# Two-layer mixer of gated pooling, two windowed attentions and layer norm

A Trainium2 kernel in raw Bass, and a series of changes to it. Each change is traced through the code, then its result is given.

The kernel runs four steps, two layers of two 512-row halves, on all five engine queues with hand-written semaphores. The sync queue streams weight units through a four-slot ring: the scalar engine copies each into `wh`, GPSIMD subtracts to form `wl`, and the PE forms each product with three matmuls so that high and low parts together keep precision. In each step a loop over four pairs makes the pooled branch and the relative-bias attention, a loop over eight tiles makes the rotary attention with sinks, and an output loop projects the mixed tiles and adds the scaled residual. The vector engine handles maxima, normalisation, gating, rotation and layer norm, and `V_` makes it wait for its own `dve` count where one instruction reads what another wrote. Layer norm of one step is finished inside the pair loop of the next, through DRAM scratch.

## The inputs

The reference program's inputs, by name, type and shape:

~~~text
x: float32 [1, 1024, 2048]
w_in: float32 [2, 2048, 5376]
a_group_w: float32 [2, 4, 128, 128]
a_scale: float32 [2, 512]
b_sinks: float32 [2, 16]
c_rel_bias: float32 [2, 8, 257]
w_out: float32 [2, 2048, 2048]
ln_gain: float32 [2, 2048]
ln_bias: float32 [2, 2048]
~~~

## The kernel

This version passes the check below. Parts that the changes do not touch are left out, as marked.

~~~python
from contextlib import ExitStack
import numpy as np
import concourse.bass as bass
from concourse import mybir
F32 = mybir.dt.float32
F32R = mybir.dt.float32r
ALU = mybir.AluOpType
ACT = mybir.ActivationFunctionType
AX = mybir.AxisListType.X
ds = bass.ds
P = 128
D = 2048
SEQ = 1024
DEPTH = 2
HALF = 512
STEPS = DEPTH * (SEQ // HALF)
KT = D // P
HD = 64
A_WIDTH = D // 4
A_GROUPS = 4
WINDOWS = (2, 4, 8, 16)
B_WIDTH = D // 2
B_HEADS = B_WIDTH // HD
B_TILES = B_HEADS // 2
C_WIDTH = D - A_WIDTH - B_WIDTH
C_PAIRS = C_WIDTH // P
CHUNK = 64
C_KEYS = 640
NEAR = 256
MAX_REL = 128
ROPE_DIM = HD // 4
ROPE_THETA = 500000.0
SCALE = float(HD) ** -0.5
ALPHA = (2.0 * DEPTH) ** 0.25
LN_EPS = 1e-5
NEG_INF = -1e30
QT = HALF // P
UNIT = 512
RING = 4
AHEAD = 3
U_C = 24
U_KV = 8
U_B = 8
U_N = 16
# ... lines 45 to 47 left out
U_STEP = O0 + 4 * U_N
MIX_A, MIX_B, MIX_C = 0, A_GROUPS, A_GROUPS + B_TILES
MIX_ORDER = list(range(MIX_B)) + list(range(MIX_C, KT)) + list(range(MIX_B, MIX_C))
MIXES = 2 * C_PAIRS + B_TILES
ROTS = 1 + B_TILES
QS = C_PAIRS + ROTS
TZ = 384
SWAP = [i + 8 if i < 8 else i - 8 if i < 16 else i for i in range(32)]
def build(nc, x, wall, a_gw, a_scale, sinks, rel_rev, ln_gain, ln_bias, rope_cos, rope_sin,
          pool_coef, pool_inv, out):
    with ExitStack() as ctx:
        def sb(name, shape, dt=F32):
            return ctx.enter_context(nc.sbuf_tensor(name, shape, dt))
        def psum(name, shape):
            return ctx.enter_context(nc.psum_tensor(name, shape, F32))
        def sem(name):
            return ctx.enter_context(nc.semaphore(name))
        x1 = nc.dram_tensor("x1_scratch", (SEQ, D), F32, kind="Internal").ap()
        res_d = nc.dram_tensor("res_scratch", (4, P, QT, 512), F32, kind="Internal").ap()
        hist_d = nc.dram_tensor("hist_scratch", (C_PAIRS, P, 4, 512), F32, kind="Internal").ap()
        tz_d = nc.dram_tensor("bias_rows_scratch", (DEPTH * 8, P * TZ), F32, kind="Internal").ap()
# ... lines 69 to 117 left out
        cq_h, cq_l = (m[:, MIX_B + 4, :] for m in (mixh, mixl))
        ya_h, ya_l = (m[:, MIX_B + 5, :] for m in (mixh, mixl))
        acc = [psum("acc0", [P, 512]), psum("acc1", [P, 512])]
        sc = [psum("sc0", [P, 1024]), psum("sc1", [P, 1024])]
        pv = psum("pv", [P, 1024])
        pv4 = pv[:, :].rearrange("p (j h q) -> p j h q", j=QT, h=2)
        even_banks = [acc[0][:, :], acc[1][:, :], sc[0][:, 0:512], sc[0][:, 512:1024]]
        odd_banks = [sc[1][:, 0:512], sc[1][:, 512:1024], pv[:, 0:512], pv[:, 512:1024]]
        w_raw = [sem(f"w_raw{i}") for i in range(RING)]
        w_hi = sem("w_hi")
        w_lo = sem("w_lo")
        w_used = sem("w_used")
        vn_full = sem("vn_full")
# ... lines 131 to 188 left out
        ln_ok = sem("ln_ok")
        ln_out = sem("ln_out")
        tzr_in = sem("tzr_in")
        tzr_ok = sem("tzr_ok")
        tz_out = sem("tz_out")
        hist_mv = sem("hist_mv")
        sp_step = sem("sp_step")
        dve = sem("dve_step")
        def layer(it):
            return it // 2
        def half(it):
            return it % 2
        def x_rows(it):
            src = x if layer(it) == 0 else x1
            return src[half(it) * HALF:(half(it) + 1) * HALF, :]
        def unit(it, r):
            return r + it * U_STEP
        block = ctx.enter_context(nc.Block())
        @block.sync
        def _(sp):
            sp.sem_inc(res_out, 16)
            def wait_alone(semaphore, value):
                sp.wait_ge(semaphore, value)
                sp.sem_inc(sp_step, 1)
            def load_unit(it, r, slot):
                sp.wait_ge(w_lo, unit(it, r) + 1)
                sp.dma_start(raw[:, slot, :], wall[layer(it), ds(r, 1)].rearrange("o p n -> (o p) n")
                             ).then_inc(w_raw[slot], 16)
            def load_ln(it, n):
                sp.wait_ge(res_out, 64 * (it + 1) + 16)
                sp.dma_start(res[:], res_d[ds(n, 1)].rearrange("o p t n -> (o p) t n")).then_inc(ln_in, 16)
                for slot, v in enumerate((ln_gain, ln_bias)):
                    sp.dma_start(prob[:, slot, 0:512], v[layer(it), ds(n, 1), :].to_broadcast([P, 512])
                                 ).then_inc(ln_in, 16)
            def store_ln(it, n):
                wait_alone(ln_ok, n + (4 * it + 1))
                dst = (x1 if layer(it) == 0 else out)[half(it) * HALF:(half(it) + 1) * HALF, :]
                sp.dma_start(dst.rearrange("(t p) (c n) -> c p t n", p=P, n=512)[ds(n, 1)]
                             .rearrange("o p t n -> (o p) t n"), res[:]).then_inc(ln_out, 16)
                wait_alone(ln_out, n * 16 + (64 * it + 16))
            for g in range(2):
                sp.dma_start(prob[:, g, 0:512], x[0:P, g * 512:(g + 1) * 512]).then_inc(xin[g], 16)
            for r in range(RING):
                load_unit(0, r, r)
            sp.dma_start(tmp[0:DEPTH * 8, 127:127 + 257], rel_rev).then_inc(tzr_in, 16)
            sp.dma_start(coef[:], pool_coef).then_inc(const_in, 16)
# ... lines 235 to 248 left out
            for it in range(STEPS):
                with sp.Fori(0, C_PAIRS) as p:
                    for s in range(U_C):
                        if s == 4:
                            sp.wait_ge(gwl_ok, p + (C_PAIRS * it + 1))
                            sp.dma_start(gw[:], a_gw[layer(it), ds(p, 1)].rearrange("o c d -> (o c) d")
                                         ).then_inc(gw_in, 16)
                        if s == 9 and half(it):
                            sp.wait_ge(w_used, unit(it, p * U_C) + (1 + RING))
                            for n, m in enumerate((mixh, mixl)):
                                sp.dma_start(m[:, MIX_B:MIX_B + 3:2, :].bitcast(F32),
                                             hist_d[ds(p, 1), :, 2 * n:2 * n + 2, :].rearrange("o p a n -> (o p) a n")
                                             ).then_inc(hist_in, 16)
                        if s == 10:
                            sp.wait_ge(bias_ok, p + (C_PAIRS * it + 1))
# ... lines 264 to 268 left out
                        if s == 12 and it:
                            sp.wait_ge(w_used, unit(it, p * U_C) + (1 + RING))
                            load_ln(it - 1, p)
                        if s == 22 and it:
                            store_ln(it - 1, p)
                        if s == 23 and not half(it):
                            wait_alone(k_ok, p + (C_PAIRS * it + 1))
                            wait_alone(v_ok, p + ((C_PAIRS + 1) * it + 1))
                            for n, m in enumerate((mixh, mixl)):
                                sp.dma_start(hist_d[ds(p, 1), :, 2 * n:2 * n + 2, :].rearrange("o p a n -> (o p) a n"),
                                             m[:, MIX_B + 1:MIX_B + 4:2, :].bitcast(F32)).then_inc(hist_out, 16)
                        if it == 0:
                            load_unit(it, p * U_C + (s + RING), s % RING)
                        else:
                            load_unit(it, p * U_C + s, s % RING)
                for s in range(U_KV):
                    if it or s >= RING:
                        load_unit(it, KV0 + s, s % RING)
                sp.wait_ge(cs_max, 8 * C_PAIRS * (it + 1))
                sp.dma_start(brope[:, 0, :], rope_cos[half(it)]).then_inc(rope_in, 16)
                sp.dma_start(brope[:, 1, :], rope_sin[half(it)]).then_inc(rope_in, 16)
                with sp.Fori(0, B_TILES) as i:
                    for s in range(U_B):
                        load_unit(it, i * U_B + (B0 + s), s % RING)
                with sp.Fori(0, 2) as m:
                    for s in range(2 * U_N):
                        load_unit(it, m * (2 * U_N) + (O0 + s), s % RING)
# ... lines 296 to 304 left out
                        if s in (14, 30):
                            n = 2 * m + s // 16
                            sp.wait_ge(res_out, n * 16 + (64 * it + 16))
                            src = x_rows(it).rearrange("(t p) (c n) -> c p t n", p=P, n=512)
                            sp.dma_start(res[:], src[ds(n, 1)].rearrange("o p t n -> (o p) t n")).then_inc(res_in, 16)
            for r in range(AHEAD):
                sp.wait_ge(w_lo, STEPS * U_STEP + r + 1)
# ... lines 312 to 316 left out
        def _(pe):
            def mm(o, lhsT, rhs, start, stop):
                return nc.tensor.matmul(o, lhsT, rhs, start=start, stop=stop)
            pe.sem_inc(w_used, RING)
            def project(it, r, q, bank, slot):
                pe.wait_ge(w_lo, unit(it, r) + (1 + RING))
                for kk in range(4):
                    k = 4 * q + kk
                    hi, lo = (w[:, slot, kk * P:(kk + 1) * P] for w in (wh, wl))
                    mm(bank, hi, xh[:, k, :], k == 0, False)
                    mm(bank, hi, xl[:, k, :], False, False)
                    last = mm(bank, lo, xh[:, k, :], False, k == KT - 1)
                last.then_inc(w_used, 1)
            def transpose_x(g, bank):
                for b in range(4):
                    last = nc.tensor.transpose(bank[:, b * P:(b + 1) * P], prob[:, g % 2, b * P:(b + 1) * P], ident[:])
                last.then_inc(tr_full, 1)
            def transpose_values(bank):
                for b in range(QT):
                    last = nc.tensor.transpose(bank[:, b * P:(b + 1) * P], tmp[:, b * P:(b + 1) * P], ident[:])
                last.then_inc(vn_full, 1)
# ... lines 338 to 351 left out
            def c_transpose(it, p, j):
                c0 = 0 if half(it) else 512 - P * j
                for h in range(2):
                    pe.wait_ge(cs_prob, p * 8 + (8 * C_PAIRS * it + 2 * j + h + 1))
                    for b in range(c0 // P, 5):
                        cs = slice(b * P, (b + 1) * P)
                        last = nc.tensor.transpose(sc[h][:, cs], prob[:, h, cs], ident[:])
                    last.then_inc(ct_full, 1)
            def attend(region, values, blocks):
                n = 3 * len(blocks)
                i = 0
                for vb, pb in blocks:
                    for v, pt in ((values[0], pth), (values[0], ptl), (values[1], pth)):
                        last = mm(region, v[:, vb, :], pt[:, pb, :, :].rearrange("p h q -> p (h q)"), i == 0, i == n - 1)
                        i += 1
                return last
            def c_attend(it, p, j):
                if j == 0:
                    pe.wait_ge(prod_ok, p * 2 + (MIXES * it + 2))
                pe.wait_ge(ct_lo, p * 8 + (8 * C_PAIRS * it + 2 * j + 2 + 2))
                v0 = 0 if half(it) else 4 - j
                attend(pv[:, 256 * j:256 * (j + 1)], (cv_h, cv_l), [(j + v, v) for v in range(v0, 5)]
                       ).then_inc(c_pv, 1)
            def b_scores(it, i):
                pe.wait_ge(bq_ok, i + ((B_TILES + 1) * it + 2))
                pe.wait_ge(bt_lo, i * 4 + (4 * B_TILES * it + 4))
                for jj in range(2):
                    for h in range(2):
                        rows = slice(HD * h, HD * (h + 1))
                        for t in range(2):
                            j = 2 * jj + t
                            c0 = HD if half(it) == 0 and j == 0 else 0
                            o = sc[h][:, 512 * jj + 192 * t + c0:512 * jj + 192 * (t + 1)]
                            qs, ks = slice(P * j, P * (j + 1)), slice(P * j + HD + c0, P * j + 2 * P)
                            mm(o, bqh[rows, qs], bkh[rows, ks], True, False)
                            mm(o, bqh[rows, qs], bkl[rows, ks], False, False)
                            last = mm(o, bql[rows, qs], bkh[rows, ks], False, True)
                        last.then_inc(bs_full, 1)
            def b_transpose(it, i, jj):
                for h in range(2):
                    pe.wait_ge(bs_prob, i * 4 + (4 * B_TILES * it + 2 * jj + h + 1))
                    for t in range(2):
                        for b in range(2):
                            if half(it) == 0 and jj == t == b == 0:
                                continue
                            c = 256 * t + P * b
                            last = nc.tensor.transpose(sc[h][:, 512 * jj + c:512 * jj + c + P], prob[:, h, c:c + P], ident[:])
                    last.then_inc(bt_full, 1)
            def b_attend(it, i, jj):
                if jj == 0:
                    pe.wait_ge(prod_ok, i + (MIXES * it + 2 * C_PAIRS + 2))
                pe.wait_ge(bt_lo, i * 4 + (4 * B_TILES * it + 2 * jj + 2 + 4))
                for t in range(2):
                    j = 2 * jj + t
                    bs = [1] if half(it) == 0 and j == 0 else [0, 1]
                    last = attend(pv[:, 256 * j:256 * (j + 1)], (bvh, bvl), [(j + b, 2 * t + b) for b in bs])
                last.then_inc(b_pv, 1)
# ... lines 409 to 414 left out
            for it in range(STEPS):
# ... lines 416 to 418 left out
                with pe.Fori(0, C_PAIRS) as p:
                    def quarter(s, bank):
                        project(it, p * U_C + s, s % 4, acc[bank][:, :], s % RING)
                    pe.wait_ge(prod_ok, p * 2 + (MIXES * it + 1))
                    for s in range(0, 4):
                        quarter(s, 0)
                    pe.wait_ge(gate_ok, p * 2 + (MIXES * it + 1))
                    for s in range(4, 8):
                        quarter(s, 1)
# ... lines 428 to 432 left out
                    for s in range(10, 12):
                        quarter(s, 0)
                    pe.wait_ge(v_ok, p + ((C_PAIRS + 1) * it + 1))
                    for s in range(12, 16):
                        quarter(s, 1)
                    pe.wait_ge(k_ok, p + (C_PAIRS * it + 1))
                    quarter(16, 0)
                    pe.wait_ge(q_ok, p + (C_PAIRS * it + 1))
# ... lines 441 to 454 left out
                    c_transpose(it, p, 2)
                    pe.wait_ge(gate_ok, p * 2 + (MIXES * it + 2))
                    pe.wait_ge(ayl_ok, p + (C_PAIRS * it + 1))
                    pe.wait_ge(gwl_ok, p + (C_PAIRS * it + 2))
                    mm(acc[0][:, :], gwh[:], ya_h, True, False)
                    mm(acc[0][:, :], gwh[:], ya_l, False, False)
                    mm(acc[0][:, :], gwl[:], ya_h, False, True).then_inc(a_full, 1)
                    quarter(22, 1)
                    c_scores(it, p, 3)
# ... lines 464 to 466 left out
                    c_attend(it, p, 3)
                pe.wait_ge(prod_ok, MIXES * it + 2 * C_PAIRS - 1 + 2)
                for s in range(4):
                    project(it, KV0 + s, s, acc[0][:, :], s % RING)
                pe.wait_ge(gate_ok, MIXES * it + 2 * C_PAIRS + 1)
                for s in range(4):
                    project(it, KV0 + 4 + s, s, acc[1][:, :], s % RING)
                pe.wait_ge(rope_raw, ROTS * it + 1)
                for s in range(4):
                    project(it, B0 + s, s, acc[0][:, :], s % RING)
                    if s == 1:
                        pe.wait_ge(vt_ok, (C_PAIRS + 1) * (it + 1))
                        transpose_values(acc[1])
                pe.wait_ge(v_ok, (C_PAIRS + 1) * (it + 1))
                for s in range(4):
                    project(it, B0 + 4 + s, s, acc[1][:, :], s % RING)
                with pe.Fori(1, B_TILES) as i:
                    def quarter(s):
                        project(it, i * U_B + (B0 + s), s % 4, acc[s // 4][:, :], s % RING)
                    pe.wait_ge(rope_raw, i + (ROTS * it + 1))
                    quarter(0)
                    b_scores(it, i - 1)
                    quarter(1)
                    quarter(2)
                    b_transpose(it, i - 1, 0)
                    quarter(3)
                    b_attend(it, i - 1, 0)
                    pe.wait_ge(gate_ok, i + (MIXES * it + 2 * C_PAIRS + 1))
                    quarter(4)
                    b_transpose(it, i - 1, 1)
                    quarter(5)
                    b_attend(it, i - 1, 1)
                    quarter(6)
                    quarter(7)
                b_scores(it, B_TILES - 1)
                for jj in range(2):
                    b_transpose(it, B_TILES - 1, jj)
                    b_attend(it, B_TILES - 1, jj)
                pe.wait_ge(rope_raw, ROTS * (it + 1))
                pe.wait_ge(gate_ok, MIXES * (it + 1) + 1)
                pe.wait_ge(bt_lo, 4 * B_TILES * (it + 1) + 4)
                pe.wait_ge(mixl_ok, 16 * it + 16)
                with pe.Fori(0, 2) as m:
                    for n in range(2):
                        banks = (even_banks, odd_banks)[n]
                        if n and it + 1 < STEPS:
                            pe.wait_ge(xl_ok, m * 8 + (16 * (it + 1) + 8))
                        if n:
                            pe.wait_ge(prod_ok, MIXES * (it + 1) + 2)
                        for k in range(KT):
                            u = n * U_N + k
                            pe.wait_ge(w_lo, unit(it, m * (2 * U_N) + (O0 + u)) + (1 + RING))
                            if k == KT - 1:
                                pe.wait_ge(mixl_ok, 16 * (it + 1) + 1)
                            for t in range(QT):
                                if k == 0:
                                    pe.wait_ge(out_free, m * 8 + (16 * it + 4 * n + t + 1))
                                ts = slice(t * P, (t + 1) * P)
                                kt = MIX_ORDER[k]
                                w_h, w_l = wh[:, u % RING, :], wl[:, u % RING, :]
                                mm(banks[t], mixh[:, kt, ts], w_h, k == 0, False)
                                mm(banks[t], mixh[:, kt, ts], w_l, False, False)
                                last = mm(banks[t], mixl[:, kt, ts], w_h, False, k == KT - 1)
                                if k == KT - 1 and t < QT - 1:
                                    last.then_inc(out_full, 1)
                            last.then_inc(w_used, 1)
                            if n == 0 and k % 2 == 1 and it + 1 < STEPS:
                                gg = k // 2
                                pe.wait_ge(prod_ok, MIXES * (it + 1) + 2)
                                if gg >= 4:
                                    pe.wait_ge(xl_ok, m * 8 + (16 * (it + 1) + gg - 3))
# ... lines 538 to 542 left out
        def _(act):
            def copy(o, i, scale=1.0):
                return nc.scalar.activation(o, i, ACT.Copy, scale=scale)
            def split(it, r, slot):
                u = unit(it, r) + AHEAD
                slot = (slot + AHEAD) % RING
                split_at(u, slot)
            def split_at(u, slot):
                act.wait_ge(w_raw[slot], (u - slot) * (16 // RING) + 16)
                act.wait_ge(w_used, u + 1)
                copy(wh[:, slot, :], raw[:, slot, :]).then_inc(w_hi, 1)
            def used(it, r):
                act.wait_ge(w_used, unit(it, r) + (1 + RING))
            def mix_hi(count, tile):
                act.wait_ge(prod_ok, count + 2)
                copy(mixh[:, ds(tile, 1), :].rearrange("p o n -> p (o n)"), tmp[:]).then_inc(mixh_ok, 1)
            def tanh_gate(bank):
                nc.scalar.activation(tmp[:], acc[bank][:, :], ACT.Tanh, scale=0.5).then_inc(tanh_ok, 1)
            def x_hi(idx, gg, bank, t):
                act.wait_ge(tr_full, idx + 1)
                copy(xh[:, 4 * (gg % 4):4 * (gg % 4) + 4, ds(t * P, P)],
                     bank.rearrange("p (k q) -> p k q", k=4)).then_inc(xh_ok, 1)
# ... lines 565 to 568 left out
            def c_exp(it, p, j):
                c0 = 0 if half(it) else 512 - P * j
                for h in range(2):
                    act.wait_ge(cs_max, p * 8 + (8 * C_PAIRS * it + 2 * j + h + 1))
                    nc.scalar.activation(prob[:, h, c0:C_KEYS], sc[h][:, c0:C_KEYS], ACT.Exp,
                                         bias=nmax[:, h, 0:1], accum_out=psums[:, h, 0:1]).then_inc(cs_exp, 1)
            def c_hi(it, p, j):
                b0 = 0 if half(it) else 4 - j
                for h in range(2):
                    act.wait_ge(ct_full, p * 8 + (8 * C_PAIRS * it + 2 * j + h + 1))
                    copy(pth[:, b0:5, h, :], sc[h][:, b0 * P:5 * P].rearrange("p (b q) -> p b q", q=P)).then_inc(ct_hi, 1)
            def b_exp(it, i, u):
                jj, h = u // 2, u % 2
                act.wait_ge(bs_max, i * 4 + (4 * B_TILES * it + u + 1))
                if jj:
                    act.wait_ge(bt_full, i * 4 + (4 * B_TILES * it + h + 1))
                for t in range(2):
                    nc.scalar.activation(prob[:, h, 256 * t + HD:256 * (t + 1)], sc[h][:, 512 * jj + 192 * t:512 * jj + 192 * (t + 1)],
                                         ACT.Exp, bias=nmax[:, u, t:t + 1], accum_out=psums[:, u, t:t + 1])
                nc.scalar.activation(esink[:, u, :], nmax[:, u, :], ACT.Exp, bias=sink1[:, 0, h:h + 1]).then_inc(bs_exp, 1)
            def b_hi(it, i, u):
                jj, h = u // 2, u % 2
                b0 = 1 if half(it) == 0 and jj == 0 else 0
                act.wait_ge(bt_full, i * 4 + (4 * B_TILES * it + u + 1))
                copy(pth[:, b0:4, h, :], sc[h][:, 512 * jj + b0 * P:512 * (jj + 1)].rearrange("p (b q) -> p b q", q=P)
                     ).then_inc(bt_hi, 1)
            def rope_copy(it, n, scale):
                if isinstance(n, int) and n == 0:
                    act.wait_ge(ayl_ok, C_PAIRS * (it + 1))
                else:
                    act.wait_ge(bq_ok, n + ROTS * it)
                copy(s0[:, 0:HALF], acc[0][:, :], scale).then_inc(rope_raw, 1)
            for it in range(STEPS):
                nb = 16 * it
                with act.Fori(0, C_PAIRS) as p:
                    def slot(s):
                        split(it, p * U_C + s, s % RING)
# ... lines 606 to 673 left out
                used(it, KV0 + 7)
                copy(tmp[:], acc[1][:, :]).then_inc(vt_ok, 1)
                split(it, B0 + 1, 1)
                split(it, B0 + 2, 2)
                act.wait_ge(vn_full, (C_PAIRS + 1) * (it + 1))
                copy(bvh[:, 1:, :], acc[1][:, :].rearrange("p (b c) -> p b c", c=P)).then_inc(vh_ok, 1)
                split(it, B0 + 3, 3)
                split(it, B0 + 4, 0)
# ... lines 682 to 690 left out
                with act.Fori(1, B_TILES) as i:
                    def slot(s):
                        split(it, i * U_B + (B0 + s), s % RING)
# ... lines 694 to 706 left out
                    b_hi(it, i - 1, 2)
                    b_hi(it, i - 1, 3)
                    slot(5)
                    act.wait_ge(rope_ok, i + ((B_TILES + 1) * it + 2))
                    copy(bqh[:], s0[:, 0:HALF]).then_inc(qh_ok, 1)
                    slot(6)
                    mix_hi(i + (nb + 2 * C_PAIRS), i + (MIX_B - 1))
                    slot(7)
                    used(it, i * U_B + (B0 + 7))
                    act.wait_ge(mixl_ok, i + (nb + 2 * C_PAIRS + 1))
                    tanh_gate(1)
                last = B_TILES - 1
                for jj in range(2):
                    b_exp(it, last, 2 * jj)
                    b_exp(it, last, 2 * jj + 1)
                    b_hi(it, last, 2 * jj)
                    b_hi(it, last, 2 * jj + 1)
                mix_hi(nb + 16, MIX_B + last)
                with act.Fori(0, 2) as m:
                    for s in range(2 * U_N):
                        split(it, m * (2 * U_N) + (O0 + s), s % RING)
                        if s < U_N and s % 2 == 1 and it + 1 < STEPS:
                            gg = s // 2
                            x_hi(m * 8 + (16 * (it + 1) + gg), gg, odd_banks[gg % 4], 2 * m + gg // 4)
                        if s % U_N == U_N - 1:
                            n = 2 * m + s // U_N
                            act.wait_ge(res_ok, n * 4 + (16 * it + 4))
                            act.dma_start(res_d[ds(n, 1)].rearrange("o p t n -> (o p) t n"), res[:]).then_inc(res_out, 16)
                act.wait_ge(ln_var, it + 1)
                nc.scalar.activation(sq[:], veps[:], ACT.Sqrt).then_inc(ln_sqrt, 1)
        @block.gpsimd
        def _(pool):
            pool.sem_inc(w_lo, RING)
            nc.gpsimd.memset(ident[:], 0.0).then_inc(ident_ok, 1)
            pool.wait_ge(ident_ok, 1)
            nc.gpsimd.affine_select(out=ident[:], in_=ident[:], compare_op=ALU.not_equal, fill=1.0, base=0,
                                    pattern=[[-1, P]], channel_multiplier=1).then_inc(ident_ok, 1)
            with pool.Fori(0, STEPS * U_STEP, RING) as u:
                for s in range(RING):
                    pool.wait_ge(w_hi, u + (s + 1))
                    pool.wait_ge(w_used, u + (s + 1))
                    nc.gpsimd.tensor_tensor(wl[:, s, :], raw[:, s, :], wh[:, s, :].bitcast(F32), ALU.subtract
                                            ).then_inc(w_lo, 1)
        @block.vector
        def _(dv):
            V = nc.vector
            count = [0, 0]
            def section(value):
                count[0], count[1] = value, 0
            def V_(ins):
                count[1] += 1
                ins.then_inc(dve, 1)
                dv.wait_ge(dve, count[0] + count[1])
# ... lines 760 to 767 left out
            def lo(o, whole, hi):
                return V.tensor_tensor(o, whole, hi.bitcast(F32), ALU.subtract)
            def x_lo(idx, gg, bank, t):
                dv.wait_ge(xh_ok, idx + 1)
                piece = (slice(None), slice(4 * (gg % 4), 4 * (gg % 4) + 4), ds(t * P, P))
                lo(xl[piece], bank.rearrange("p (k q) -> p k q", k=4), xh[piece]).then_inc(xl_ok, 1)
            def gate_ready(n, bank):
                dv.wait_ge(tanh_ok, n)
                V.scalar_tensor_tensor(gate[:], tmp[:], 1.0, acc[bank][:, :], ALU.add, ALU.mult).then_inc(gate_ok, 1)
            def mix_lo(n, tile):
                dv.wait_ge(mixh_ok, n)
                t = mixh[:, ds(tile, 1), :].rearrange("p o n -> p (o n)")
                lo(mixl[:, ds(tile, 1), :].rearrange("p o n -> p (o n)"), tmp[:], t).then_inc(mixl_ok, 1)
            def attention_product(gates):
                dv.wait_ge(gate_ok, gates + 1)
                for h in range(2):
                    rows = slice(HD * h, HD * (h + 1))
                    last = V.scalar_tensor_tensor(tmp[rows, :].rearrange("p (j q) -> p j q", q=P), pv4[rows, :, h, :], 0.5,
                                                  gate[rows, :].rearrange("p (j q) -> p j q", q=P), ALU.mult, ALU.mult)
                last.then_inc(prod_ok, 1)
            def c_max(it, p, j):
                c0 = 0 if half(it) else 512 - P * j
                for h in range(2):
                    s = sc[h]
                    dv.wait_ge(cs_full, p * 8 + (8 * C_PAIRS * it + 2 * j + h + 1))
                    if half(it):
                        V.memset(s[HD:P, 0:CHUNK], NEG_INF)
                    a = max(c0, C_KEYS - NEAR)
                    V_(V.tensor_tensor(s[:, a:C_KEYS], s[:, a:C_KEYS],
                                       brope[:, 1, NEAR * h + a - (C_KEYS - NEAR):NEAR * (h + 1)], ALU.add))
                    V.tensor_reduce(nmax[:, h, 0:1], s[:, c0:C_KEYS], AX, ALU.max, negate=True).then_inc(cs_max, 1)
            def c_normalise(it, p, j):
                c0 = 0 if half(it) else 512 - P * j
                for h in range(2):
                    dv.wait_ge(cs_exp, p * 8 + (8 * C_PAIRS * it + 2 * j + h + 1))
                    V_(V.reciprocal(rinv[:, h, 0:1], psums[:, h, 0:1]))
                    V.tensor_scalar(prob[:, h, c0:C_KEYS], prob[:, h, c0:C_KEYS], rinv[:, h, 0:1], None, ALU.mult
                                    ).then_inc(cs_prob, 1)
            def c_lo(it, p, j):
                b0 = 0 if half(it) else 4 - j
                for h in range(2):
                    dv.wait_ge(ct_hi, p * 8 + (8 * C_PAIRS * it + 2 * j + h + 1))
                    lo(ptl[:, b0:5, h, :], sc[h][:, b0 * P:5 * P].rearrange("p (b q) -> p b q", q=P), pth[:, b0:5, h, :]
                       ).then_inc(ct_lo, 1)
# ... lines 812 to 823 left out
            def b_normalise(it, i, u):
                h = u % 2
                dv.wait_ge(bs_exp, i * 4 + (4 * B_TILES * it + u + 1))
                V_(V.tensor_tensor(mx[:, u, :], psums[:, u, :], esink[:, u, :], ALU.add))
                V_(V.reciprocal(rinv[:, u, :], mx[:, u, :]))
                for t in range(2):
                    cs = slice(256 * t + HD, 256 * (t + 1))
                    last = V.tensor_scalar(prob[:, h, cs], prob[:, h, cs], rinv[:, u, t:t + 1], None, ALU.mult)
                last.then_inc(bs_prob, 1)
            def b_lo(it, i, u):
                jj, h = u // 2, u % 2
                b0 = 1 if half(it) == 0 and jj == 0 else 0
                dv.wait_ge(bt_hi, i * 4 + (4 * B_TILES * it + u + 1))
                lo(ptl[:, b0:4, h, :], sc[h][:, 512 * jj + b0 * P:512 * (jj + 1)].rearrange("p (b q) -> p b q", q=P),
                   pth[:, b0:4, h, :]).then_inc(bt_lo, 1)
            def sinks_of(it, i):
                V_(V.tensor_copy(sink1[:, 0, :], sink_s[:, layer(it), ds(i, 1), :].rearrange("p o h -> p (o h)")))
                V_(V.tensor_scalar(sink1[:, 1, :], sink1[:, 0, :], -1.0, None, ALU.mult))
            def rotate(n):
                dv.wait_ge(rope_raw, n)
                x_, y_ = s0[:, 0:HALF], s1[:, 0:HALF]
                V.tensor_tensor(y_, x_, brope[:, 0, :], ALU.mult)
                V_(V.stream_shuffle(x_, x_, SWAP))
                V_(V.tensor_tensor(x_, x_, brope[:, 1, :], ALU.mult))
                V.tensor_tensor(x_, x_, y_, ALU.add).then_inc(rope_ok, 1)
            def rotated(o, hi, n):
                dv.wait_ge(qh_ok, n)
                lo(o, s0[:, 0:HALF], hi).then_inc(bq_ok, 1)
            def layer_norm(it, n):
                dv.wait_ge(ln_in, n * 48 + (192 * it + 48))
# ... lines 854 to 857 left out
                for slot, op in ((0, ALU.mult), (1, ALU.add)):
                    v = prob[:, slot, 0:512].rearrange("p (o n) -> p o n", o=1).to_broadcast([P, QT, 512])
                    last = V.tensor_tensor(res[:], res[:], v, op)
                    if slot == 0:
                        V_(last)
                last.then_inc(ln_ok, 1)
            dv.wait_ge(tzr_in, 16)
            section(0)
# ... lines 866 to 868 left out
            for g in range(16):
                x_lo(g, g, odd_banks[g % 4], g // 4)
            dv.wait_ge(tz_out, 16)
            total = count[1]
            for it in range(STEPS):
                pc, nb = C_PAIRS * it, 16 * it
                per_c = 23 + (2 if it else 0) - half(it)
                with dv.Fori(0, C_PAIRS) as p:
                    section(p * per_c + total)
                    V.tensor_copy(coef1[:], coef[:, ds(p, 1), :].rearrange("p o n -> p (o n)"))
                    V.tensor_copy(inv1[:], inv16[:, ds(p, 1), :].rearrange("p o n -> p (o n)"))
                    V.tensor_copy(scale1[:], scale_s[:, layer(it), ds(p, 1)])
                    if half(it):
                        V_(V.tensor_copy(av[:, 0:16], a_tail[:, ds(p, 1), :].rearrange("p o n -> p (o n)")))
                    else:
                        V_(V.memset(av[:, 0:16], 0.0))
                    dv.wait_ge(av_ok, p + (pc + 1))
                    N = 16 + HALF
                    V_(V.tensor_tensor(s0[:, 1:N], av[:, 1:N], av[:, 0:N - 1], ALU.add))
                    V_(V.scalar_tensor_tensor(s1[:, 3:N], s0[:, 1:N - 2], coef1[:, 0:1], s0[:, 3:N], ALU.mult, ALU.add))
                    V_(V.scalar_tensor_tensor(s0[:, 7:N], s1[:, 3:N - 4], coef1[:, 1:2], s1[:, 7:N], ALU.mult, ALU.add))
                    V_(V.scalar_tensor_tensor(s1[:, 15:N], s0[:, 7:N - 8], coef1[:, 2:3], s0[:, 15:N], ALU.mult, ALU.add))
# ... lines 891 to 904 left out
                    lo(cv_l[:, 4:8, :], acc[1][:, :].rearrange("p (b c) -> p b c", c=P), cv_h[:, 4:8, :])\
                        .then_inc(v_ok, 1)
                    dv.wait_ge(bias_in, p * 16 + (16 * pc + 16))
                    for h in range(2):
# ... lines 909 to 914 left out
                    dv.wait_ge(kh_ok, p + (pc + 1))
                    lo(ck_l[:, HALF:2 * HALF], acc[0][:, :], ck_h[:, HALF:2 * HALF]).then_inc(k_ok, 1)
                    if it:
                        layer_norm(it - 1, p)
                    dv.wait_ge(qh_ok, p + ((C_PAIRS + B_TILES + 1) * it + 1))
                    V.scalar_tensor_tensor(cq_l, acc[1][:, :], SCALE, cq_h.bitcast(F32), ALU.mult, ALU.subtract).then_inc(q_ok, 1)
                    dv.wait_ge(bias_ok, p + (pc + 2))
                    c_max(it, p, 0)
# ... lines 923 to 931 left out
                    dv.wait_ge(a_full, p + (pc + 1))
                    V.scalar_tensor_tensor(tmp[:], acc[0][:, :], scale1[:], gate[:], ALU.mult, ALU.mult).then_inc(prod_ok, 1)
                    mix_lo(p * 2 + (nb + 1), p + MIX_A)
                    c_max(it, p, 3)
                    c_normalise(it, p, 3)
                    c_lo(it, p, 3)
                    gate_ready(p * 2 + ((2 * C_PAIRS + B_TILES) * it + 2), 1)
                    dv.wait_ge(c_pv, p * 4 + (4 * pc + 4))
                    attention_product(p * 2 + (MIXES * it + 2))
                    mix_lo(p * 2 + (nb + 2), p + MIX_C)
                    if not half(it):
                        dv.wait_ge(hist_out, p * 32 + (32 * C_PAIRS * layer(it) + 32))
                    assert count[1] == per_c, (it, count[1])
                total += C_PAIRS * per_c
                section(total)
                dv.wait_ge(rope_raw, ROTS * it + 1)
                if half(it):
                    for t in (bkh, bkl):
                        V.tensor_copy(t[:, 0:P], t[:, HALF:HALF + P])
                    V.tensor_copy(bvh[:, 0, :], bvh[:, QT, :])
                    V.tensor_copy(bvl[:, 0, :], bvl[:, QT, :]).then_inc(hist_mv, 1)
                V.memset(prob[:, :, 0:512].rearrange("p s (t c) -> p s t c", t=2)[:, :, :, 0:HD], 0.0)
                dv.wait_ge(rope_in, 32 * (it + 1))
                rotate(ROTS * it + 1)
                if half(it):
                    dv.wait_ge(hist_mv, layer(it) + 1)
                rotated(bkl[:, P:], bkh[:, P:], QS * it + C_PAIRS + 1)
                dv.wait_ge(vh_ok, (C_PAIRS + 1) * (it + 1))
                lo(bvl[:, 1:, :], acc[1][:, :].rearrange("p (b c) -> p b c", c=P), bvh[:, 1:, :]).then_inc(v_ok, 1)
                rotate(ROTS * it + 2)
                rotated(bql[:], bqh[:], QS * it + C_PAIRS + 2)
                gate_ready(MIXES * it + 2 * C_PAIRS + 1, 1)
                total += count[1]
                per_b = 2 + 2 * 4 + 2 * 4 + 2
                with dv.Fori(1, B_TILES) as i:
                    section((i - 1) * per_b + total)
                    sinks_of(it, i - 1)
                    for u in (0, 1):
                        b_max(it, i - 1, u)
                    for u in (0, 1):
# ... lines 972 to 977 left out
                        b_normalise(it, i - 1, u)
                    rotate(i + (ROTS * it + 2))
                    for u in (2, 3):
                        b_lo(it, i - 1, u)
                    rotated(bql[:], bqh[:], i + (QS * it + C_PAIRS + 2))
                    dv.wait_ge(b_pv, i * 2 + 2 * B_TILES * it)
                    attention_product(i + (MIXES * it + 2 * C_PAIRS))
                    mix_lo(i + (nb + 2 * C_PAIRS), i + (MIX_B - 1))
                    gate_ready(i + (MIXES * it + 2 * C_PAIRS + 1), 1)
                    assert count[1] == per_b, count[1]
                total += (B_TILES - 1) * per_b
                section(total)
                last_tile = B_TILES - 1
# ... lines 991 to 993 left out
                        b_max(it, last_tile, u)
                    for u in (2 * jj, 2 * jj + 1):
                        b_normalise(it, last_tile, u)
                    for u in (2 * jj, 2 * jj + 1):
                        b_lo(it, last_tile, u)
                dv.wait_ge(b_pv, 2 * B_TILES * (it + 1))
                attention_product(MIXES * (it + 1))
                mix_lo(nb + 16, MIX_B + last_tile)
                total += count[1]
                with dv.Fori(0, 2) as m:
                    for n in range(2):
                        if n == 0 and it + 1 < STEPS:
                            for gg in range(8):
# ... lines 1007 to 1009 left out
                        for t in range(QT):
                            if t < QT - 1:
                                dv.wait_ge(out_full, c * 3 + (12 * it + t + 1))
                            else:
                                dv.wait_ge(w_used, unit(it, c * U_N + (O0 + U_N)) + RING)
                            V.scalar_tensor_tensor(res[:, t, :], res[:, t, :], ALPHA, (even_banks, odd_banks)[n][t],
                                                   ALU.mult, ALU.add).then_inc(out_free, 1)
                        dv.wait_ge(out_free, c * 4 + (16 * it + 4 + 8))
                        for t in range(QT):
                            V.bn_stats(stats[:, t, ds(c, 1), :].rearrange("p o s -> p (o s)"), res[:, t, :]).then_inc(res_ok, 1)
                section(total)
                dv.wait_ge(res_ok, 16 * (it + 1))
# ... lines 1022 to 1039 left out
    def tile(v, i):
        return v[i * P:(i + 1) * P]
    def heads(v, i):
        return np.concatenate([v[i * HD:(i + 1) * HD], v[(i + B_TILES) * HD:(i + B_TILES + 1) * HD]])
# ... lines 1044 to 1083 left out
def kernel(x, w_in, a_group_w, a_scale, b_sinks, c_rel_bias, w_out, ln_gain, ln_bias):
# ... lines 1085 to 1090 left out
    for name, a in given.items():
        a = np.ascontiguousarray(a)
        arrays[f"in_{name}"] = a
        args[name] = nc.dram_tensor(f"in_{name}", a.shape, mybir.dt.from_np(a.dtype), kind="ExternalInput").ap()
    out = nc.dram_tensor("out", (SEQ, D), F32, kind="ExternalOutput").ap()
# ... lines 1096 to 1099 left out
~~~

## The check

Each version is built for the chip and then run in the instruction-level simulator with its race detector on. The run must end, and the outputs must be finite and agree with the reference within bounds. A version can fail by a data race (a PSUM bank conflict among them), a semaphore race, a deadlock, NaN or inf, wrong values, a read of memory that it has not written, or a refusal by the build. The simulator fills memory that was never written with NaN and refuses most reads of bytes that still belong to an earlier tile.

## Change 1, to the kernel above

This one passes the check and is taken as given; some later changes start from it.

~~~diff
--- before.py
+++ after.py
@@ -272,8 +272,8 @@
                         if s == 22 and it:
                             store_ln(it - 1, p)
                         if s == 23 and not half(it):
-                            wait_alone(k_ok, p + (C_PAIRS * it + 1))
-                            wait_alone(v_ok, p + ((C_PAIRS + 1) * it + 1))
+                            sp.wait_ge(k_ok, p + (C_PAIRS * it + 1))
+                            sp.wait_ge(v_ok, p + ((C_PAIRS + 1) * it + 1))
                             for n, m in enumerate((mixh, mixl)):
                                 sp.dma_start(hist_d[ds(p, 1), :, 2 * n:2 * n + 2, :].rearrange("o p a n -> (o p) a n"),
                                              m[:, MIX_B + 1:MIX_B + 4:2, :].bitcast(F32)).then_inc(hist_out, 16)
~~~

## Change 2, to the kernel above

~~~diff
--- before.py
+++ after.py
@@ -499,11 +499,14 @@
                     quarter(6)
                     quarter(7)
                 b_scores(it, B_TILES - 1)
-                for jj in range(2):
-                    b_transpose(it, B_TILES - 1, jj)
-                    b_attend(it, B_TILES - 1, jj)
+                pe.wait_ge(gate_ok, MIXES * (it + 1))
+                for s in range(4):
+                    project(it, O0 - 4 + s, s, acc[1][:, :], s % RING)
+                    if s in (2, 3):
+                        b_attend(it, B_TILES - 1, s - 2)
+                    if s in (1, 2):
+                        b_transpose(it, B_TILES - 1, s - 1)
                 pe.wait_ge(rope_raw, ROTS * (it + 1))
-                pe.wait_ge(gate_ok, MIXES * (it + 1) + 1)
                 pe.wait_ge(bt_lo, 4 * B_TILES * (it + 1) + 4)
                 pe.wait_ge(mixl_ok, 16 * it + 16)
                 with pe.Fori(0, 2) as m:
@@ -521,6 +524,8 @@
                             for t in range(QT):
                                 if k == 0:
                                     pe.wait_ge(out_free, m * 8 + (16 * it + 4 * n + t + 1))
+                                    if n == 0 and t == QT - 1:
+                                        pe.wait_ge(gate_ok, MIXES * (it + 1) + 1)
                                 ts = slice(t * P, (t + 1) * P)
                                 kt = MIX_ORDER[k]
                                 w_h, w_l = wh[:, u % RING, :], wl[:, u % RING, :]
~~~

The change projects units `O0 - 4` to `O0 - 1` into `acc[1]` among the last B tile's transposes and attends, and moves a `gate_ok` wait into the output loop. Two things are to be checked: whether each weight unit is projected exactly once, so that `w_used` matches its waiters, and whether `acc[1]` is overwritten only after the last `gate_ready` has read it.

Trip `i` = 7 projects `i * U_B + (B0 + s)` for `s` 4 to 7, the units `B0 + 60` to `B0 + 63`. The eight tiles take 64 units from `B0` up to `O0`, so these are `O0 - 4` to `O0 - 1`, and the added loop projects them a second time. `w_used` gains four too many per step. Slot 0 of `wh` already holds unit `O0`, written by the scalar engine's `slot(5)`, so the products are wrong as well.

`pe.wait_ge(gate_ok, MIXES * (it + 1))` asks for 16 in step 0, the count that trip 7 already had before `quarter(4)`. The last `tanh_gate(1)` starts after `used(it, i * U_B + (B0 + 7))`, hence after `quarter(7)`, so 16 cannot cover it. `b_scores` waits on `bq_ok` and `bt_lo`, which reach back to `copy(bqh[:], s0[:, 0:HALF])` and `b_hi(it, i - 1, 3)`, both ahead of that tanh.

The first repeated matmul therefore writes `acc[1]` unordered against the tanh's read. The Trainium skill's PSUM page says such bank sharing is not arbitrated. Wrong weights would show only in later values; the race comes first.

Verdict: it fails with a data race.

Result: the version failed with a data race.

~~~text
PsumBankConflict: PSUM bank conflict (core 0): PE WRITE(acc1) and the earlier Activation READ(acc1) both use PSUM bank 1, partitions 0-31, and nothing orders them: the earlier instruction is Activation instruction #442 and engine PE is only synchronized with Activation instructions through #438. Two engines may not access one 2048-byte PSUM bank within the same 32-partition quadrant at the same time, reads included and whether or not their bytes overlap (here partitions 0-127 on Activation and 0-127 on PE): the bank is one single-ported RAM per partition and the hardware does not arbitrate. On trn2 the NEFF runs to completion and NRT reports TRAINIUM_NC_ERROR_TYPE_PSUM_COLLISION (NRT_EXEC_COMPLETED_WITH_ERR, code 1004), a colliding read can return corrupted data and a colliding Activation or DVE write is mostly dropped; measured for every pairing of a PE write, an Activation read or write and a DVE read or write in one block, clean across quadrants and across banks. Order the two with a semaphore wait, or put them on different banks. (neuron-cc's scheduler fences such pairs, in a pass concourse does not run; Tile serializes the accesses to each PSUM bank.)
[cut]
~~~

## Change 3, on top of change 1

~~~diff
--- before.py
+++ after.py
@@ -192,7 +192,6 @@
         tzr_ok = sem("tzr_ok")
         tz_out = sem("tz_out")
         hist_mv = sem("hist_mv")
-        sp_step = sem("sp_step")
         dve = sem("dve_step")
         def layer(it):
             return it // 2
@@ -207,9 +206,6 @@
         @block.sync
         def _(sp):
             sp.sem_inc(res_out, 16)
-            def wait_alone(semaphore, value):
-                sp.wait_ge(semaphore, value)
-                sp.sem_inc(sp_step, 1)
             def load_unit(it, r, slot):
                 sp.wait_ge(w_lo, unit(it, r) + 1)
                 sp.dma_start(raw[:, slot, :], wall[layer(it), ds(r, 1)].rearrange("o p n -> (o p) n")
@@ -221,11 +217,11 @@
                     sp.dma_start(prob[:, slot, 0:512], v[layer(it), ds(n, 1), :].to_broadcast([P, 512])
                                  ).then_inc(ln_in, 16)
             def store_ln(it, n):
-                wait_alone(ln_ok, n + (4 * it + 1))
+                sp.wait_ge(ln_ok, n + (4 * it + 1))
                 dst = (x1 if layer(it) == 0 else out)[half(it) * HALF:(half(it) + 1) * HALF, :]
                 sp.dma_start(dst.rearrange("(t p) (c n) -> c p t n", p=P, n=512)[ds(n, 1)]
                              .rearrange("o p t n -> (o p) t n"), res[:]).then_inc(ln_out, 16)
-                wait_alone(ln_out, n * 16 + (64 * it + 16))
+                sp.wait_ge(ln_out, n * 16 + (64 * it + 16))
             for g in range(2):
                 sp.dma_start(prob[:, g, 0:512], x[0:P, g * 512:(g + 1) * 512]).then_inc(xin[g], 16)
             for r in range(RING):
@@ -284,9 +280,6 @@
                 for s in range(U_KV):
                     if it or s >= RING:
                         load_unit(it, KV0 + s, s % RING)
-                sp.wait_ge(cs_max, 8 * C_PAIRS * (it + 1))
-                sp.dma_start(brope[:, 0, :], rope_cos[half(it)]).then_inc(rope_in, 16)
-                sp.dma_start(brope[:, 1, :], rope_sin[half(it)]).then_inc(rope_in, 16)
                 with sp.Fori(0, B_TILES) as i:
                     for s in range(U_B):
                         load_unit(it, i * U_B + (B0 + s), s % RING)
@@ -778,8 +771,7 @@
                 dv.wait_ge(mixh_ok, n)
                 t = mixh[:, ds(tile, 1), :].rearrange("p o n -> p (o n)")
                 lo(mixl[:, ds(tile, 1), :].rearrange("p o n -> p (o n)"), tmp[:], t).then_inc(mixl_ok, 1)
-            def attention_product(gates):
-                dv.wait_ge(gate_ok, gates + 1)
+            def attention_product():
                 for h in range(2):
                     rows = slice(HD * h, HD * (h + 1))
                     last = V.scalar_tensor_tensor(tmp[rows, :].rearrange("p (j q) -> p j q", q=P), pv4[rows, :, h, :], 0.5,
@@ -842,9 +834,9 @@
             def rotate(n):
                 dv.wait_ge(rope_raw, n)
                 x_, y_ = s0[:, 0:HALF], s1[:, 0:HALF]
-                V.tensor_tensor(y_, x_, brope[:, 0, :], ALU.mult)
-                V_(V.stream_shuffle(x_, x_, SWAP))
-                V_(V.tensor_tensor(x_, x_, brope[:, 1, :], ALU.mult))
+                V_(V.stream_shuffle(y_, x_, SWAP))
+                V_(V.tensor_tensor(y_, y_, brope[:, 1, :], ALU.mult))
+                V_(V.tensor_tensor(x_, x_, brope[:, 0, :], ALU.mult))
                 V.tensor_tensor(x_, x_, y_, ALU.add).then_inc(rope_ok, 1)
             def rotated(o, hi, n):
                 dv.wait_ge(qh_ok, n)
@@ -937,7 +929,7 @@
                     c_lo(it, p, 3)
                     gate_ready(p * 2 + ((2 * C_PAIRS + B_TILES) * it + 2), 1)
                     dv.wait_ge(c_pv, p * 4 + (4 * pc + 4))
-                    attention_product(p * 2 + (MIXES * it + 2))
+                    attention_product()
                     mix_lo(p * 2 + (nb + 2), p + MIX_C)
                     if not half(it):
                         dv.wait_ge(hist_out, p * 32 + (32 * C_PAIRS * layer(it) + 32))
@@ -962,7 +954,7 @@
                 rotated(bql[:], bqh[:], QS * it + C_PAIRS + 2)
                 gate_ready(MIXES * it + 2 * C_PAIRS + 1, 1)
                 total += count[1]
-                per_b = 2 + 2 * 4 + 2 * 4 + 2
+                per_b = 2 + 2 * 4 + 2 * 4 + 3
                 with dv.Fori(1, B_TILES) as i:
                     section((i - 1) * per_b + total)
                     sinks_of(it, i - 1)
@@ -981,7 +973,7 @@
                         b_lo(it, i - 1, u)
                     rotated(bql[:], bqh[:], i + (QS * it + C_PAIRS + 2))
                     dv.wait_ge(b_pv, i * 2 + 2 * B_TILES * it)
-                    attention_product(i + (MIXES * it + 2 * C_PAIRS))
+                    attention_product()
                     mix_lo(i + (nb + 2 * C_PAIRS), i + (MIX_B - 1))
                     gate_ready(i + (MIXES * it + 2 * C_PAIRS + 1), 1)
                     assert count[1] == per_b, count[1]
@@ -997,7 +989,7 @@
                     for u in (2 * jj, 2 * jj + 1):
                         b_lo(it, last_tile, u)
                 dv.wait_ge(b_pv, 2 * B_TILES * (it + 1))
-                attention_product(MIXES * (it + 1))
+                attention_product()
                 mix_lo(nb + 16, MIX_B + last_tile)
                 total += count[1]
                 with dv.Fori(0, 2) as m:
~~~

The change removes `wait_alone`, the `rope_cos` and `rope_sin` loads into `brope` and the `gate_ok` wait in `attention_product`, and makes `rotate` shuffle into `y_`, with `per_b` one higher. Two things are to be checked: whether the vector engine's wait on `rope_in` is met in every step, and whether `gate` is completely written by `gate_ready` before `attention_product` reads it.

The two removed DMAs each carried `.then_inc(rope_in, 16)`, 32 per step, while `dv.wait_ge(rope_in, 32 * (it + 1))` still asks for 32 in step 0. That wait has lost its supply and would stall the vector engine, but it stands behind all four trips of the C loop.

`gate_ready` writes `gate[:]` and raises `gate_ok`. In the C loop the next vector lines are `dv.wait_ge(c_pv, p * 4 + (4 * pc + 4))` and `attention_product()`, which reads `gate[rows, :]`; no vector instruction lies between. `c_pv` comes from `c_attend(it, p, 3)` on the PE, whose `ct_lo` wait reaches back to `c_lo(it, p, 3)`, issued before `gate_ready`. So `c_pv` says nothing about the write of `gate`. The deleted `dv.wait_ge(gate_ok, gates + 1)` named that write's own signal.

The Trainium skill's VectorE page states that program order and the pipeline drain do not make a same-engine read-after-write safe, so a chip can read stale columns too. The first pair of step 0 reads `gate` unordered, a data race met before the `rope_in` wait.

Verdict: it fails with a data race.

Result: the version failed with a data race.

~~~text
RaceCondition: Single-core race (core 0)
READ(gate) without proper synchronization with prior op WRITE(gate) which is DVE instruction #83, but this READ is only synchronized with DVE instructions through #82.
Prior Instruction I-13716 : DVE TensorScalarPtr wait:S[tanh_ok]>=R[DVE_tmp_13713] out=[dt.float32@gate_set:[[512, 128], [1, 512]]] in=[dt.float32@tmp_set:[[512, 128], [1, 512]], 1, dt.float32@acc1_set:[[512, 128], [1, 512]]] op0=AluOpType.add reverse0=False op1=AluOpType.mult reverse1=False apply_transpose=False is_tensor_scalar_addr=False is_scalar_tensor_tensor=True is_tensor_tensor_scan=False negate_second_output=False  update:S[gate_ok]++1
[cut]
~~~

## Change 4, on top of change 1

~~~diff
--- before.py
+++ after.py
@@ -192,7 +192,6 @@
         tzr_ok = sem("tzr_ok")
         tz_out = sem("tz_out")
         hist_mv = sem("hist_mv")
-        sp_step = sem("sp_step")
         dve = sem("dve_step")
         def layer(it):
             return it // 2
@@ -207,9 +206,6 @@
         @block.sync
         def _(sp):
             sp.sem_inc(res_out, 16)
-            def wait_alone(semaphore, value):
-                sp.wait_ge(semaphore, value)
-                sp.sem_inc(sp_step, 1)
             def load_unit(it, r, slot):
                 sp.wait_ge(w_lo, unit(it, r) + 1)
                 sp.dma_start(raw[:, slot, :], wall[layer(it), ds(r, 1)].rearrange("o p n -> (o p) n")
@@ -221,11 +217,11 @@
                     sp.dma_start(prob[:, slot, 0:512], v[layer(it), ds(n, 1), :].to_broadcast([P, 512])
                                  ).then_inc(ln_in, 16)
             def store_ln(it, n):
-                wait_alone(ln_ok, n + (4 * it + 1))
+                sp.wait_ge(ln_ok, n + (4 * it + 1))
                 dst = (x1 if layer(it) == 0 else out)[half(it) * HALF:(half(it) + 1) * HALF, :]
                 sp.dma_start(dst.rearrange("(t p) (c n) -> c p t n", p=P, n=512)[ds(n, 1)]
                              .rearrange("o p t n -> (o p) t n"), res[:]).then_inc(ln_out, 16)
-                wait_alone(ln_out, n * 16 + (64 * it + 16))
+                sp.wait_ge(ln_out, n * 16 + (64 * it + 16))
             for g in range(2):
                 sp.dma_start(prob[:, g, 0:512], x[0:P, g * 512:(g + 1) * 512]).then_inc(xin[g], 16)
             for r in range(RING):
@@ -842,9 +838,9 @@
             def rotate(n):
                 dv.wait_ge(rope_raw, n)
                 x_, y_ = s0[:, 0:HALF], s1[:, 0:HALF]
-                V.tensor_tensor(y_, x_, brope[:, 0, :], ALU.mult)
-                V_(V.stream_shuffle(x_, x_, SWAP))
-                V_(V.tensor_tensor(x_, x_, brope[:, 1, :], ALU.mult))
+                V_(V.stream_shuffle(y_, x_, SWAP))
+                V_(V.tensor_tensor(y_, y_, brope[:, 1, :], ALU.mult))
+                V_(V.tensor_tensor(x_, x_, brope[:, 0, :], ALU.mult))
                 V.tensor_tensor(x_, x_, y_, ALU.add).then_inc(rope_ok, 1)
             def rotated(o, hi, n):
                 dv.wait_ge(qh_ok, n)
@@ -962,7 +958,7 @@
                 rotated(bql[:], bqh[:], QS * it + C_PAIRS + 2)
                 gate_ready(MIXES * it + 2 * C_PAIRS + 1, 1)
                 total += count[1]
-                per_b = 2 + 2 * 4 + 2 * 4 + 2
+                per_b = 2 + 2 * 4 + 2 * 4 + 3
                 with dv.Fori(1, B_TILES) as i:
                     section((i - 1) * per_b + total)
                     sinks_of(it, i - 1)
~~~

The change replaces `wait_alone` in `store_ln` with plain waits, and makes `rotate` shuffle into `y_` with one more `V_` call, raising `per_b` by one. Two things are to be checked: whether the `ln_ok` and `ln_out` waits keep each store of `res` ordered against its writers, and whether `per_b` equals the loop body's `V_` calls, so that every `dve` wait matches.

`last.then_inc(ln_ok, 1)` sits on the add of `slot` 1, which rewrites `res` after `V_(last)` has completed the multiply. `sp.wait_ge(ln_ok, n + (4 * it + 1))` counts one per column block, four per step, so the store issues behind that add. The store adds 16 to `ln_out`, 64 per step, and `sp.wait_ge(ln_out, n * 16 + (64 * it + 16))` stops the sync queue for the full count, which the Trainium skill's DMA page equates with landed data. The next loads into `res`, from `load_ln` or the residual, are issued on that same queue afterwards. The removed increments only raised `sp_step` behind these waits.

`V_` adds one to `dve` and waits for `count[0] + count[1]`. `rotate` sent two instructions through it and now sends three, once per trip, so `per_b` goes from 20 to 21 and `assert count[1] == per_b, count[1]` still holds. `total` advances by 7 × 21 = 147. Each `V_` completes before the next reader: `y_` takes the shuffle before `x_` is scaled, and the sum is the same two products.

Verdict: it passes the check.

Result: the version passed the check.

## Change 5, on top of change 4

~~~diff
--- before.py
+++ after.py
@@ -280,9 +280,6 @@
                 for s in range(U_KV):
                     if it or s >= RING:
                         load_unit(it, KV0 + s, s % RING)
-                sp.wait_ge(cs_max, 8 * C_PAIRS * (it + 1))
-                sp.dma_start(brope[:, 0, :], rope_cos[half(it)]).then_inc(rope_in, 16)
-                sp.dma_start(brope[:, 1, :], rope_sin[half(it)]).then_inc(rope_in, 16)
                 with sp.Fori(0, B_TILES) as i:
                     for s in range(U_B):
                         load_unit(it, i * U_B + (B0 + s), s % RING)
~~~

The change removes the sync engine's wait on `cs_max` and the two loads of `rope_cos` and `rope_sin` into `brope` that follow it in each step. Two things are to be checked: whether `brope` holds the cosines and sines of the current half when `rotate` reads it, and whether `rope_in` reaches the `32 * (it + 1)` that the vector engine waits for.

`c_max` adds a slice of `brope[:, 1, ...]` to the C scores, so that row carries score bias through the C loop. The removed wait on `cs_max`, 32 in step 0, let the loads replace it once the last maximum was taken. Without the loads neither row receives cosines or sines. `rotate` would multiply by the wrong data, but a wait stands in front of it.

That wait is `dv.wait_ge(rope_in, 32 * (it + 1))`. The two removed DMAs each added 16, the 32 of one step, so in step 0 the vector engine asks for 32 and the count stays at 0.

Behind the stalled wait lie `rotate(ROTS * it + 1)`, which raises `rope_ok`, and the `lo` into `bvl`, which brings `v_ok` to 5. The PE gets no further than `pe.wait_ge(v_ok, (C_PAIRS + 1) * (it + 1))`, and the scalar engine, if nothing holds it earlier, no further than its `rope_ok` wait before `copy(bqh[:], s0[:, 0:HALF])`. Its splits stop, so `w_hi` stops, GPSIMD's `w_lo` stops, and `load_unit` on the sync queue waits for `w_lo`. Every engine is parked: a deadlock.

Verdict: it deadlocks.

Result: the version deadlocked.

~~~text
DeadlockException: Deadlock detected!
simulate(): machine quiescent with 41 timeline(s) still parked — deadlock:
  core 0 I-10551: parked on SemWait { wait: SyncWait { sync_type: semaphore, id: 132, ant_name: Some("rope_ok"), wait_mode: sem_ge_imm, wait_value: Some(1), wait_reg: None }, receive_overhead_ns: 8 }
  core 0 I-10553: parked on DeviceAcquire { device: Engine { engine: Activation, component: WAIT_STAGE }, role: OTHER, parts: DeviceParts { mask: 65535, mode: 0 } }
  core 0 I-13424: parked on SemWait { wait: SyncWait { sync_type: semaphore, id: 104, ant_name: Some("w_hi"), wait_mode: sem_ge_reg, wait_value: None, wait_reg: Some("Pool_tmp_13421") }, receive_overhead_ns: 8 }
[cut]
~~~
